# A change to a kernel

A Trainium2 kernel in raw Bass. Each change is traced through the code before it is run; then its result is given, and at the end why.

## The inputs

From the reference program:

~~~python
D_MODEL = 1024
BATCH = 1
SEQ = 256
DEPTH = 2
N_MIXERS = 2
N_POOL_GROUPS = 4
POOL_GROUP = D_MODEL // N_POOL_GROUPS
POOL_WINDOWS = (2, 4, 8, 16)
N_HEADS = 16
QK_NOPE = 64
QK_ROPE = 32
V_HEAD = 64
Q_LORA = D_MODEL // 4
KV_LORA = D_MODEL // 8
ROPE_THETA = 10000.0
D_FF = 11 * D_MODEL // 4
Q_BLOCK = 128
EPS = 1e-6
N_MOD = 9
N_POOL_LAYERS = (DEPTH + 1) // 2
N_MLA_LAYERS = DEPTH // 2
ATTN_SCALE = (QK_NOPE + QK_ROPE) ** -0.5
DEPTH_2 = 1
N_HEADS_A = 8
N_KV_HEADS_A = 2
HEAD_DIM_A = 64
IDX_HEADS = 8
IDX_DIM = 64
TOPK_MAX = 256
CONV_CH = 512
CONV_WIDTH = 31
N_MEM = 256
MEM_HEADS = 4
MEM_HEAD_DIM = 128
N_BRANCHES = 3
N_GROUPS = 4
EXPERTS_PER_GROUP = 8
N_EXPERTS = N_GROUPS * EXPERTS_PER_GROUP
TOP_K_INNER = 2
D_FF_EXPERT = 256
IN_COLS = sum(SPLIT_SIZES)
_drawn_inputs = setup_inputs
def setup_inputs(seed=0):
    out = dict(first_inputs(seed))
    for name, value in second_inputs(seed + 1).items():
        if name != "x":
            out[name + "_2"] = value
    return out
def setup_inputs(seed=0):
    import zlib
    import numpy as np
    out = dict(_drawn_inputs(seed))
    spreads = {}
    factors = {'pool_b': 2.883,
     'mla_q_norm': 4.269,
     'g_mix_2': 3.305,
     'b_gate_2': 8.0,
     'g_qa_2': 8.0,
     'g_ka_2': 8.0,
     'g_idx_k_2': 5.437,
     'conv_b_2': 8.0,
     'ln_g_2': 15.05,
     'ln_b_2': 37.712,
     'g_mem_2': 8.0,
     'g_qm_2': 8.0,
     'g_km_2': 8.0,
     'b_rg_2': 64.0,
     'b_re_2': 58.167,
     'g_ffn_2': 7.681}
    for name, (base, spread) in spreads.items():
        noise = np.random.default_rng([zlib.crc32(name.encode()), seed]).standard_normal(out[name].shape)
        drawn = base * np.exp(spread * noise) if base else spread * noise
        out[name] = __import__('jax').numpy.asarray(drawn.astype(out[name].dtype))
    for name, factor in factors.items():
        out[name] = (out[name] * factor).astype(out[name].dtype)
    return out
~~~

## The kernel

This version passes the check below. Parts that the changes do not touch are left out, as marked.

~~~python
from contextlib import ExitStack
import numpy as np
import concourse.bass as bass
from concourse import mybir
F32 = mybir.dt.float32
F32R = mybir.dt.float32r
I32 = mybir.dt.int32
AF = mybir.ActivationFunctionType
ALU = mybir.AluOpType
AX_X = mybir.AxisListType.X
P = 128
T = 2
S = 256
D = 1024
KD = D // P
EPS = 1e-6
CHUNK = 2048
# ... lines 18 to 26 stand in the diff
GATE0 = 2888
CONVW = 31
# ... lines 29 to 45 stand in the diff
        self.n, self.of, self.final = 0, {}, False
    def put(self, *name):
        self.n += 1
        if name:
            self.same(*name)
        return 1
    def same(self, *name):
        if self.final:
            assert self.of[name] == self.n, name
        else:
            assert name not in self.of, name
            self.of[name] = self.n
# ... lines 58 to 66 left out
class Engine:
    def __init__(self, e, sem, values, end):
        self.e, self.sem, self.values, self.end = e, sem, values, end
        self.top = {}
        self.unit_at = self.chunk_at = self.split_at = 0
        self.later, self.rate, self.after = Later(), 1.5, None
        self.holder = {}
    def wait_ge(self, sem, value):
        if value > self.top.get(sem.name, 0):
            self.e.wait_ge(sem, value)
            self.top[sem.name] = value
    def own(self):
        self.wait_ge(self.sem, self.values.n)
    def frees(self, bank, sem, values, *name):
        self.holder[bank] = (sem, values, name)
    def take(self, bank):
        if bank in self.holder:
            sem, values, name = self.holder[bank]
            self.wait_ge(sem, values(*name))
# ... lines 86 to 89 left out
class Later:
    def __init__(self):
        self.steps, self.left = [], 0.0
    def add(self, step, name=None):
        self.steps.append([step, next(step), name])
    def one(self):
        step, weight, name = self.steps[0]
        weight = next(step, None)
        if weight is None:
            self.steps.pop(0)
# ... lines 100 to 110 left out
def plan(I):
# ... lines 112 to 118 left out
    def wide(key, w, r0):
        v = w[r0:r0 + 256, :].rearrange("(k p) n -> p k n", p=P)
        chunks.append((key, [(v, 0)], 2, D, True))
    def ada(i, j):
        for k0 in (0, 4):
            rows(("ada", i, j), I["ada_w"][i], k0, 4, j * 512, 512, conv=False)
    def ffn(i, s):
        w = I["ffn_w_in"][i, s].rearrange("(k p) (g n) -> p k g n", p=P, g=2)
        for b in range(NFF):
            for k0 in (0, 4):
                pieces = [(w[:, k0:k0 + 4, g, b * 256:(b + 1) * 256], g * 256) for g in (0, 1)]
# ... lines 130 to 137 stand in the diff
    ffn(0, 0)
    for b in range(2):
        block(("kv",), I["w_mem_kv_2"][0], b * 512, 512)
    for a in ADA_POOL:
        ada(*a)
    chunks.append((("pw",), [(I["pool_w"][0].rearrange("g (k p) n -> p (g k) n", p=P), 0)], 8, 256, False))
    for a in ADA_GAP[0, 0]:
        ada(*a)
    ffn(0, 1)
    for a in ADA_GAP[0, 1]:
        ada(*a)
    ffn(1, 0)
    for a in ADA_GAP[1, 0]:
        ada(*a)
    block(("mi",), I["mla_w_in"][0], 0, 416)
    ada(*ADA_MLA[0])
    for nm in ("mla_w_uk", "mla_w_uv"):
        chunks.append(((nm,), [(I[nm].rearrange("a c h d -> c a (h d)"), 0)], 1, 1024, False))
# ... lines 156 to 165 stand in the diff
        block(("pj",), I["w_in_2"][0], c0, n)
    for g in (0, 2, 1):
        for c in range(2):
# ... lines 169 to 175 left out
    for _ in range(2):
# ... lines 177 to 186 left out
def build(nc, I, out_ap):
    ctx = ExitStack()
    with ctx:
        def sb(name, shape, dt=F32):
            return ctx.enter_context(nc.sbuf_tensor(name, shape, dt))
        def sem(name):
            return ctx.enter_context(nc.semaphore(name))
        pe_done, act_done, dve_done = sem("pe_done"), sem("act_done"), sem("dve_done")
        tp, ta, tv = Values(), Values(), Values()
        PS = ctx.enter_context(nc.psum_tensor("banks", [P, 8, 512], F32))
        PB = [PS[:, i, :] for i in range(8)]
        raw = [sb(f"raw{i}", [P, CHUNK]) for i in range(NRAW)]
        uh = [sb(f"uh{i}", [P, UNIT], F32R) for i in range(NUNIT)]
        ul = [sb(f"ul{i}", [P, UNIT], F32R) for i in range(NUNIT)]
        ident = sb("ident", [P, P])
        x = sb("x", [P, T, D])
        hh = sb("hh", [P, KD, S], F32R)
        hl = sb("hl", [P, KD, S], F32R)
        Gs = sb("Gs", [P, 3, D])
        G = [Gs[:, i, :] for i in range(3)]
        bh = sb("bh", [P, 4, S], F32R)
        bl = sb("bl", [P, 4, S], F32R)
        gT_h = [bh[:, 2 * i:2 * i + 2, :] for i in range(2)]
        gT_l = [bl[:, 2 * i:2 * i + 2, :] for i in range(2)]
        sg = sb("sg", [P, T, 256])
        ug = [sb(f"ug{i}", [P, T, 256]) for i in range(2)]
        full = sb("full", [P, 2, 512])
        ab = sb("ab", [P, 6, 2, KD])
        ngc = sb("ngc", [P, 96])
        cc = sb("cc", [P, 48])
        sc = sb("sc", [P, KD])
        st = sb("st", [P, 280])
        flag = st[:, 276:278].bitcast(I32)
        comb = Gs[:, 0, 0:64].rearrange("p (t n) -> p t n", t=T)
        AR = sb("arena", [P, ARENA])
# ... lines 222 to 227 stand in the diff
        lbh = lambda k, t: bh[:, k, t * P:(t + 1) * P]
        lbl = lambda k, t: bl[:, k, t * P:(t + 1) * P]
        def ypsum2(t):
            return PS[:, 2 * t:2 * t + 2, :].rearrange("p a b -> p (a b)")
        class Arena:
            def __init__(self, at=0):
                self.at = at
            def __call__(self, *shape):
                n = int(np.prod(shape))
                a = AR[:, self.at:self.at + n]
                self.at += n
                assert self.at <= ARENA, self.at
# ... lines 240 to 244 left out
        xn = Arena()(T, D)
        xf = xn.rearrange("p a b -> p (a b)")
# ... lines 247 to 252 stand in the diff
                 ("ln_g_2", 4), ("ln_b_2", 4), ("g_mem_2", 8))
        where, NSMALL = {}, 0
# ... lines 255 to 257 left out
        def col(nm, k):
            return cc[:, where[nm] + k:where[nm] + k + 1]
        A = Arena(XN_END)
        hp = A(KD, 272)
        sA, sB = A(2, 272), A(2, 272)
        zT = A(KD, S)
# ... lines 264 to 270 stand in the diff
        kr = A(T, 1536)
        vr = A(T, 1024)
        cqT = xf[:, 1024:1536].rearrange("p (a b) -> p a b", b=S)
        ckT = xf[:, 1536:1792]
        ropeC = A(2, T, 16)
        qk = [wide_bufs[0], wide_bufs[1]]
# ... lines 277 to 283 stand in the diff
        QK = A(T, 19, 64)
        V = A(T, 128)
# ... lines 286 to 294 left out
        pr6 = [wide_bufs[2], A(512)]
# ... lines 296 to 308 left out
        A = Arena(XN_END)
# ... lines 310 to 317 left out
        sel = [A(T, P) for _ in range(2)]
        selT = [A(264) for _ in range(2)]
        ysb = A(D)
        xo = A(T, D)
        gx = xn
        chunks, units, main_chunks = plan(I)
        main_units = sum(2 for c in chunks[:main_chunks] if c[4])
        unit_of = {}
# ... lines 326 to 331 stand in the diff
            landed.append(fills[m % NRAW])
        def take_unit(eng, key):
# ... lines 334 to 340 left out
        def take_raw(eng, key):
# ... lines 342 to 345 left out
            return m, raw[m % NRAW][:, 0:kk * n].rearrange("p (k n) -> p k n", n=n)
        def stream(sp, lo, hi):
            for m in range(lo, hi):
                if m >= NRAW:
                    if chunks[m - NRAW][4]:
                        sp.wait_ge(dve_done, tv("lo", unit_of[m - NRAW, 1]))
                    else:
                        sp.wait_ge(pe_done, tp("raw", m - NRAW))
                key, pieces, kk, n, conv = chunks[m]
                slot = raw[m % NRAW][:, 0:kk * n].rearrange("p (k n) -> p k n", n=n)
                for v, c0 in pieces:
                    sp.e.dma_start(slot[:, :, c0:c0 + v.shape[-1]], v).then_inc(ring[m % NRAW], 16)
        def may_split(eng, upto):
# ... lines 359 to 362 left out
            return m < NRAW or chunks[m - NRAW][4] or eng.chunk_at > m - NRAW
        def split_high(act, upto):
            while may_split(act, upto):
# ... lines 366 to 368 left out
                act.wait_ge(ring[m % NRAW], landed[m])
                if u >= NUNIT:
                    act.wait_ge(pe_done, tp("used", u - NUNIT))
                act.e.activation(uh[r][:, 0:w], raw[m % NRAW][:, h * w:(h + 1) * w], AF.Copy).then_inc(
# ... lines 373 to 440 left out
        def loaded(name):
            if name not in L:
                L[name] = sem(f"load_{name}")
            return L[name]
        def keep_busy(pe, b, n):
            pe.take(b)
            pe.wait_ge(loaded("ident"), 16)
            pe.wait_ge(loaded("sum4"), 16)
# ... lines 449 to 452 left out
        def idle(*weights):
            for w in weights:
                yield w
        def ada_parts_pe(pe, a, b):
            i, j = a
            r = i * 18 + j
            got = [take_raw(pe, ("ada", i, j)) for _ in range(2)]
            pe.wait_ge(loaded("ident"), 16)
            pe.wait_ge(loaded("ada_b"), 16)
            pe.take(b)
            pe.e.matmul(PB[b][0:32, :], ident[0:36, r:r + 1].to_broadcast([36, 32]), adab[0:36, :],
                        start=True, stop=False)
            pe.wait_ge(act_done, ta("sc"))
            for k in range(KD):
                m, w = got[k // 4]
                g = (k + 1) % 4
                pe.wait_ge(ring[m % NRAW], landed[m])
                mm = pe.e.matmul(PB[b][32 * g:32 * g + 32, :], sc[:, k:k + 1].to_broadcast([P, 32]), w[:, k % 4, :],
                                 start=(k < 3), stop=(k >= 4))
                if k % 4 == 3:
                    mm.then_inc(pe_done, tp.put("raw", m))
            tp.same("ada_p", a)
            pe.frees(b, act_done, ta, "ada_c", a)
        def ada_skip(eng, a):
            for _ in range(2):
                skip_raw(eng, ("ada",) + a)
        def ada_copy_act(act, a, b, buf):
            act.wait_ge(pe_done, tp("ada_p", a))
            act.own()
            act.e.activation(buf, PB[b], AF.Copy).then_inc(act_done, ta.put("ada_c", a))
        def ada_total_pe(pe, a, b, buf):
            pe.wait_ge(act_done, ta("ada_c", a))
            pe.wait_ge(loaded("sum4"), 16)
            pe.take(b)
            pe.e.matmul(PB[b], sum4[:, :], buf, start=True, stop=True).then_inc(pe_done, tp.put("ada_t", a))
            pe.frees(b, dve_done, tv, "ada_e", a)
        def ada_end_dve(dve, a, b):
            i, j = a
            s, kind, half = i * 3 + j // 6, (j // 2) % 3, j % 2
            dve.wait_ge(pe_done, tp("ada_t", a))
            if kind == 2:
                g = G[s % 3][:, half * 512:half * 512 + 512]
                dve.wait_ge(loaded(f"G{s}"), 16)
                dve.e.scalar_tensor_tensor(g, PB[b], 1.0, g, ALU.add, ALU.mult).then_inc(
                    dve_done, tv.put("ada_e", a))
                return
            d = full[:, 1, :].rearrange("p (a b) -> p a b", b=P)
            dst = ab[:, s, 1 - kind, half * 4:half * 4 + 4]
            dve.own()
            dve.e.tensor_tensor(d, PB[b].rearrange("p (a b) -> p a b", b=P),
                                ident[:, :].unsqueeze(1).to_broadcast([P, 4, P]), ALU.mult).then_inc(
# ... lines 504 to 510 left out
            tv.same("ada_e", a)
        def total_step_pe(pe, w, a, b, buf):
            yield w
            ada_total_pe(pe, a, b, buf)
# ... lines 515 to 530 stand in the diff
                act.later.add(idle(1.6, 1.6, 1.6))
        def gap_totals_pe(pe, pieces):
            for n, a in enumerate(pieces):
                pe.later.add(idle(1.6, 1.6))
                pe.later.add(total_step_pe(pe, 1.6, a, 7, spare[n]))
        def gap_totals_dve(dve, pieces):
            for n, a in enumerate(pieces):
                dve.later.add(idle(1.6, 1.6))
                dve.later.add(end_step_dve(dve, 1.6, a, 7))
        def rstd_dve(dve, q, dst, ss, n, weight=1.0):
            c = ss.shape[-1]
            v, r, a = st[:, 128:128 + c], st[:, 160:160 + c], st[:, 192:192 + c]
# ... lines 543 to 553 left out
        def rstd_act(act, q, c):
            act.wait_ge(dve_done, tv("v", q))
            act.e.activation(st[:, 160:160 + c], st[:, 128:128 + c], AF.Sqrt).then_inc(act_done, ta.put("root", q))
        def squares_act(act, dst, src, *name, junk=full[:, :, :].rearrange("p a b -> p (a b)")):
            act.own()
            act.e.activation(junk, src, AF.Square, accum_out=dst).then_inc(act_done, ta.put(*name))
# ... lines 560 to 564 left out
        def diag_dve(dve, q):
            dve.wait_ge(act_done, ta("xsq", q, 1))
            rstd_dve(dve, ("diag", q), st[:, 6:8], st[:, 4:6], D)
            dve.own()
            for t in range(T):
                dve.e.tensor_scalar(dgx[t], ident[:, :], st[:, 6 + t:7 + t], None, ALU.mult).then_inc(
                    dve_done, tv.put("dg", q, t))
        def turn_pe(pe, q, K, src, ready, bk=(4, 5, 6, 7), diag=False, last=("tl",), by=None):
            ready()
            pe.wait_ge(loaded("ident"), 16)
            for g in range(K // 2):
# ... lines 576 to 585 left out
                sem_, values = by or (dve_done, tv)
                pe.frees(b, sem_, values, last[0], q, g)
# ... lines 588 to 608 left out
        def low_dve(dve, q, g, dst_h, dst_l):
            dve.wait_ge(act_done, ta("th", q, g))
            dve.e.tensor_tensor(dst_l[:, 2 * g:2 * g + 2, :], full_parts(g), dst_h[:, 2 * g:2 * g + 2, :].bitcast(F32),
                                ALU.subtract).then_inc(dve_done, tv.put("tl", q, g))
# ... lines 613 to 625 left out
        def parts_ready(pe, q):
            return lambda k: pe.wait_ge(dve_done, tv("tl", q, k // 2))
        def pre_pe(pe, s, gap=()):
# ... lines 629 to 636 left out
        def pre_act(act, s, gap=(), first=False):
# ... lines 638 to 642 left out
        def pre_dve(dve, s, gap=(), first=False):
# ... lines 644 to 648 left out
        def post_act(act, s, *name):
            act.wait_ge(loaded("sum4"), 16)
            act.e.activation(st[:, 258:259], sum4[:, 0:1], AF.Sqrt).then_inc(act_done, ta.put())
# ... lines 652 to 656 left out
        def post_dve(dve, s, weight, *name):
            dve.wait_ge(pe_done, tp(*name))
            dve.own()
            dve.e.tensor_tensor(xn[:, 1, :], ypsum2(1), G[s % 3], ALU.mult).then_inc(dve_done, tv.put("mul", s, 1))
            dve.wait_ge(act_done, ta("sq", s, 0))
            dve.e.tensor_tensor(xn[:, 0, :], ypsum2(0), G[s % 3], ALU.mult).then_inc(dve_done, tv.put("mul", s, 0))
# ... lines 663 to 748 left out
        def nothing(b):
            return None
# ... lines 751 to 758 stand in the diff
            y_frees(pe, "x", q, 0)
            pe.later.flush()
# ... lines 761 to 771 stand in the diff
            act.later.flush()
# ... lines 773 to 780 stand in the diff
            dve.later.flush()
        def gap_parts_pe(pe, pieces):
            for n, a in enumerate(pieces):
                ada_parts_pe(pe, a, 6 + n)
        def gap_skip(eng, pieces):
            for a in pieces:
                ada_skip(eng, a)
        START_BUFS = [full[:, 0, :]] + wide_bufs
        x_junk = AR[:, XN_END + 2 * D:XN_END + 3 * D]
        def start_pe(pe):
            pe.wait_ge(loaded("ident"), 16)
            pe.wait_ge(loaded("c"), 16)
            pe.e.transpose(PB[7][:, 0:8], stk0, ident[0:8, 0:8]).then_inc(pe_done, tp.put("cT"))
            pe.wait_ge(loaded("norm_g"), 16)
            pe.e.transpose(PB[6][:, 0:96], stk1, ident[0:96, 0:96]).then_inc(pe_done, tp.put("ngT"))
            pe.frees(6, dve_done, tv, "ngc")
            for n, a in enumerate(ADA_ORDER[:4]):
                ada_parts_pe(pe, a, n)
            for n, a in enumerate(ADA_ORDER[:4]):
                ada_total_pe(pe, a, n, START_BUFS[n])
            pe.wait_ge(loaded("small"), 16 * len(SMALL))
            pe.e.transpose(PB[7][:, 0:NSMALL], stk2[0:NSMALL, :], ident[0:NSMALL, 0:NSMALL]).then_inc(
                pe_done, tp.put("smallT"))
            pe.frees(7, dve_done, tv, "cc")
        def start_act(act):
            act.wait_ge(pe_done, tp("cT"))
            act.e.activation(sc[:, :], PB[7][:, 0:8], AF.Silu).then_inc(act_done, ta.put("sc"))
            diag_act(act, 0, lambda t: act.wait_ge(loaded(f"x{t}"), 16), junk=x_junk)
            for n, a in enumerate(ADA_ORDER[:4]):
                ada_skip(act, a)
                ada_copy_act(act, a, n, START_BUFS[n])
            split_high(act, 1)
        def start_dve(dve):
            dve.wait_ge(pe_done, tp("ngT"))
            dve.e.tensor_copy(ngc[:, :], PB[6][:, 0:96]).then_inc(dve_done, tv.put("ngc"))
            dve.wait_ge(loaded("ident"), 16)
            diag_dve(dve, 0)
            for n, a in enumerate(ADA_ORDER[:4]):
                ada_skip(dve, a)
                ada_end_dve(dve, a, n)
# ... lines 821 to 834 stand in the diff
            yield 0.7
        def mem_norm_dve(dve):
# ... lines 837 to 839 left out
            dve.wait_ge(act_done, ta("memsq"))
            rstd_dve(dve, "mem", st[:, 10:12], st[:, 8:10], D)
            for t in range(T):
                yield 0.7
                dve.own()
                dve.e.tensor_scalar(mrow[:, t, :], mrow[:, t, :], st[:, 10 + t:11 + t], None, ALU.mult).then_inc(
                    dve_done, tv.put("mem", t))
        MEM_STEPS = (0.5, 0.5, 1.0, 0.7, 0.7)
        def kv_pe(pe):
            turn_pe(pe, "mem", KD, lambda t, k: mrow[:, t, k * P:(k + 1) * P],
                    lambda: pe.wait_ge(dve_done, tv("mem", 1)), last=("tf",))
            ready = parts_ready(pe, "mem")
            linear(pe, ("kv",), KD, lh, ll, ready, [[4], [5]], done=("k",))
            linear(pe, ("kv",), KD, lh, ll, ready, [[6], [7]], done=("v",))
            for t in range(T):
                pe.frees(4 + t, act_done, ta, "k", t)
                pe.frees(6 + t, act_done, ta, "v", t)
        def kv_act(act):
            scaled_act(act, "mem", KD, hh)
            act.wait_ge(dve_done, tv("tl", "mem", 3))
            post_act(act, 0, "out", 0, NFF - 1)
# ... lines 861 to 868 left out
                act.e.activation(VM[:, t, :], PB[6 + t], AF.Copy).then_inc(act_done, ta.put("v", t))
        def kv_dve(dve):
# ... lines 871 to 879 stand in the diff
            for n, a in enumerate(ADA_POOL):
                ada_parts_pe(pe, a, POOL_BANKS[n])
            m, w = take_raw(pe, ("pw",))
            pe.wait_ge(loaded("pool"), 48)
# ... lines 884 to 890 stand in the diff
                        pe.take(b)
                    pe.e.matmul(PB[b][:, c0:c0 + 256], sum4[0:1, :], pbb[0:1, g * 256:g * 256 + 256],
                                start=True, stop=False)
                    pe.wait_ge(dve_done, tv("z", g))
                    pe.wait_ge(ring[m % NRAW], landed[m])
                    for k in range(2):
                        mm = pe.e.matmul(PB[b][:, c0:c0 + 256], zT[:, 2 * g + k, t * P:(t + 1) * P], w[:, 2 * g + k, :],
                                         start=False, stop=(k == 1))
            mm.then_inc(pe_done, tp.put("raw", m))
            tp.same("pool")
            for t in range(T):
                for h in range(2):
                    pe.frees(YB[t][h], dve_done, tv, "yp", t, h)
            gap_parts_pe(pe, ADA_GAP[0, 0])
# ... lines 905 to 911 stand in the diff
            act.e.activation(st[:, 258:259], sum4[:, 0:1], AF.Sqrt).then_inc(act_done, ta.put())
            for t in range(T):
                act.wait_ge(dve_done, tv("yp", t, 1))
                squares_act(act, st[:, 4 + t:5 + t], xn[:, t, :], "sq", 1, t)
            rstd_act(act, ("post", 1), T)
        def pool_dve(dve):
            for g in range(4):
                dve.wait_ge(pe_done, tp("T", 1, g))
                dve.own()
                for k in range(2):
                    kk = 2 * g + k
                    dve.e.tensor_scalar(hp[:, kk, 8:264], bank_parts(g)[:, k, :], ab[:, 1, 0, kk:kk + 1],
                                        ab[:, 1, 1, kk:kk + 1], ALU.mult, ALU.add).then_inc(dve_done, tv.put())
                tv.same("tf", 1, g)
            for a in ADA_POOL:
                ada_skip(dve, a)
            skip_raw(dve, ("pw",))
            dve.wait_ge(loaded("pool"), 48)
            for g in range(4):
                src, n = hp[:, 2 * g:2 * g + 2, :], 272
# ... lines 932 to 940 left out
                z = zT[:, 2 * g:2 * g + 2, :]
# ... lines 942 to 945 left out
                dve.e.tensor_tensor(z, z, hp[:, 2 * g:2 * g + 2, 8:264], ALU.subtract).then_inc(
# ... lines 947 to 952 left out
            for t in range(T):
                for h in range(2):
                    dve.e.tensor_tensor(xn[:, t, h * 512:(h + 1) * 512], PB[YB[t][h]], psb[:, h * 512:(h + 1) * 512],
                                        ALU.mult).then_inc(dve_done, tv.put("yp", t, h))
            for t in range(T):
                dve.wait_ge(act_done, ta("sq", 1, t))
                dve.own()
                dve.e.tensor_tensor(xn[:, t, :], xn[:, t, :], G[1], ALU.mult).then_inc(dve_done, tv.put())
# ... lines 961 to 1069 left out
        def heads_dve(dve, A, extra=None):
# ... lines 1071 to 1108 left out
        def mla_pe(pe):
# ... lines 1110 to 1125 left out
            for n, nm in enumerate(("mla_w_uk", "mla_w_uv")):
                m, w = take_raw(pe, (nm,))
                pe.wait_ge(ring[m % NRAW], landed[m])
                for t in range(T):
                    for c in range(2):
                        b = YB[t][c]
                        pe.take(b)
                        mm = pe.e.matmul(PB[b][:, :], ckT[:, t * P:(t + 1) * P], w[:, 0, c * 512:(c + 1) * 512],
                                         start=True, stop=True)
                        if (t, c) == (1, 1):
                            mm.then_inc(pe_done, tp.put("raw", m))
                            tp.same("kv", n, t, c)
                        else:
                            mm.then_inc(pe_done, tp.put("kv", n, t, c))
                        pe.frees(b, act_done, ta, "kv", n, t, c)
            pe.later.flush()
            wq = [take_raw(pe, ("uq",)) for _ in range(2)]
            for t in range(T):
                for c in range(3):
                    b = QB[t][c]
                    pe.take(b)
                    for k in range(2):
                        m, w = wq[k]
                        pe.wait_ge(ring[m % NRAW], landed[m])
# ... lines 1150 to 1152 left out
                    if c == 1:
                        pe.frees(b, dve_done, tv, "q", t, c)
                    else:
# ... lines 1156 to 1172 stand in the diff
            ada_skip(act, ADA_MLA[0])
            for t in range(T):
                act.wait_ge(dve_done, tv("lat", t))
                for c, (a, n) in enumerate(LAT):
                    squares_act(act, st[:, 10 + 2 * c + t:11 + 2 * c + t], lat[:, t, a:a + n], "latsq", t, c,
# ... lines 1178 to 1184 stand in the diff
                    for c in range(2):
                        src = PB[YB[t][c]]
                        act.wait_ge(pe_done, tp("kv", n, t, c))
# ... lines 1188 to 1195 left out
                skip_raw(act, ("uq",))
            for t in range(T):
                for c in (0, 2):
# ... lines 1199 to 1212 stand in the diff
            units_dve(dve, ("mi",), KD)
            ada_skip(dve, ADA_MLA[0])
# ... lines 1215 to 1218 left out
            rstd_dve(dve, "cq", st[:, 16:18], st[:, 10:12], 256)
            rstd_dve(dve, "ck", st[:, 18:20], st[:, 12:14], 128)
            dve.own()
            for t in range(T):
                for c, (a, n) in enumerate(LAT):
                    dve.e.tensor_scalar(lat[:, t, a:a + n], lat[:, t, a:a + n], st[:, 16 + 2 * c + t:17 + 2 * c + t],
                                        None, ALU.mult).then_inc(dve_done, tv.put())
                tv.same("latn", t)
# ... lines 1227 to 1234 left out
            dve.wait_ge(loaded("rope16"), 16)
# ... lines 1236 to 1244 left out
            for t in range(T):
                dve.wait_ge(pe_done, tp("q", t, 1))
                dve.e.tensor_copy(qr[:, t, 512:1024], PB[QB[t][1]]).then_inc(dve_done, tv.put("q", t, 1))
# ... lines 1248 to 1261 stand in the diff
        QA = Heads("qa", 8, 64, 64, lambda h, t: QK[:, t, h, :], lambda h, t: QK[:, t, 8 + h, :], 4,
                   lambda c, h: V[:, c, h * 64:(h + 1) * 64],
# ... lines 1264 to 1272 left out
        def norm_weights(nh, hd, gains):
            out = [nh * hd * 2.1e-3] * T + [1.5]
            for t in range(T):
                out += [nh * hd * 1.1e-3] + [n * hd * 1.1e-3 for _, n, _ in gains]
# ... lines 1277 to 1281 left out
        def norm_idle(q):
            return idle(*norm_weights(*NORMS[q][1:]))
# ... lines 1284 to 1292 left out
        def norm_dve(dve, q, ready):
# ... lines 1294 to 1305 left out
            for t in range(T):
# ... lines 1307 to 1310 left out
                for a, n, g in gains:
                    yield n * hd * 1.1e-3
                    dve.wait_ge(loaded("gains"), 16 * 5)
# ... lines 1314 to 1316 left out
        def rope_steps_dve(dve, key, a, n, ready):
            for t in range(T):
                yield n * 0.22
                dve.wait_ge(loaded("rope32"), 16)
# ... lines 1321 to 1377 left out
        def index_dve(dve):
# ... lines 1379 to 1394 left out
            dve.wait_ge(loaded("cap"), 16)
# ... lines 1396 to 1431 left out
        def taps_act(act, taps, n):
            for i, (k, j) in taps.some(n):
# ... lines 1434 to 1436 left out
                act.e.activation(dg[i % 8], ident[:, :], AF.Copy, scale=cw[:, k, j:j + 1]).then_inc(
# ... lines 1438 to 1447 left out
        def gates_pe(pe, g, c):
            j = 2 * g + c
            pe.wait_ge(loaded("b_gate"), 16)
# ... lines 1451 to 1482 left out
        def mix_pe(pe):
# ... lines 1484 to 1486 left out
            def conv_turn():
                pe.wait_ge(loaded("conv_w"), 16)
# ... lines 1489 to 1630 left out
        def mix_dve(dve):
# ... lines 1632 to 1639 left out
            for n in range(len(PROJ)):
                units_dve(dve, ("pj",), KD, mid=conv_weights if n == 3 else None)
                if n == 1:
                    for t in range(T):
                        dve.wait_ge(act_done, ta("pj", 1, t))
                        dve.e.tensor_tensor(ca[:, t, :], ca[:, t, :], full[:, t, :], ALU.mult).then_inc(
# ... lines 1646 to 1674 left out
            for t in range(T):
# ... lines 1676 to 1680 left out
                dve.e.tensor_copy(st[:, 50 + t:51 + t], s2[:, 1:2]).then_inc(dve_done, tv.put())
# ... lines 1682 to 1716 left out
        def route_pe(pe):
# ... lines 1718 to 1730 left out
            pe.wait_ge(loaded("moe"), 16 * 7)
# ... lines 1732 to 1771 left out
        def route_dve(dve):
            dve.wait_ge(act_done, ta("xsq", "moe", 1))
            rstd_dve(dve, ("diag", "moe"), st[:, 6:8], st[:, 4:6], D)
            dve.own()
            dve.wait_ge(loaded("g_ffn"), 16)
# ... lines 1777 to 1782 left out
            dve.wait_ge(loaded("moe"), 16 * 7)
# ... lines 1784 to 2076 left out
        def tensor(e):
            pe = Engine(e, pe_done, tp, main_units)
            start_pe(pe)
            sub_ffn_pe(pe, 0, 0, between=lambda b: pe.later.add(idle(*MEM_STEPS)) if b == 5 else None)
            kv_pe(pe)
            pool_pe(pe)
            sub_ffn_pe(pe, 0, 1, gap=ADA_GAP[0, 0])
            gap_parts_pe(pe, ADA_GAP[0, 1])
# ... lines 2085 to 2091 stand in the diff
            with pe.e.If(too_many(pe)):
                dense_pe(pe)
            assert pe.chunk_at == len(chunks)
        def scalar(e):
            act = Engine(e, act_done, ta, main_units)
            act.e.dma_start(stk1, I["norm_g"].rearrange("i m (k p) -> (i m k) p", p=P)).then_inc(loaded("norm_g"), 16)
            for t in range(T):
                act.e.dma_start(x[:, t, :], I["x"][0, t * P:(t + 1) * P, :]).then_inc(loaded(f"x{t}"), 16)
            start_act(act)
            sub_ffn_act(act, 0, 0, between=lambda b: act.later.add(mem_norm_act(act)) if b == 5 else None, first=True)
            kv_act(act)
            pool_act(act)
            sub_ffn_act(act, 0, 1, gap=ADA_GAP[0, 0])
            gap_skip(act, ADA_GAP[0, 1])
            post_act(act, 2, "out", 2, NFF - 1)
            sub_ffn_act(act, 1, 0, gap=ADA_GAP[0, 1])
# ... lines 2108 to 2114 stand in the diff
            experts_act(act)
            with act.e.If(too_many(act)):
                dense_act(act)
        def vector(e):
            dve = Engine(e, dve_done, tv, main_units)
            start_dve(dve)
            sub_ffn_dve(dve, 0, 0, between=lambda b: dve.later.add(mem_norm_dve(dve)) if b == 5 else None, first=True)
            kv_dve(dve)
            pool_dve(dve)
            sub_ffn_dve(dve, 0, 1, gap=ADA_GAP[0, 0])
            gap_skip(dve, ADA_GAP[0, 1])
            post_dve(dve, 2, 0.5, "out", 2, NFF - 1)
            sub_ffn_dve(dve, 1, 0, gap=ADA_GAP[0, 1])
# ... lines 2128 to 2134 stand in the diff
            experts_dve(dve)
            with dve.e.If(too_many(dve)):
                dense_dve(dve)
        def gpsimd(e):
            pool = Engine(e, None, None, 0)
            def load(name, dst, src):
                pool.e.dma_start(dst, src).then_inc(loaded(name), 16)
            def gate_norm(s):
# ... lines 2143 to 2160 stand in the diff
            for i, nm in enumerate(("g_qa_2", "g_ka_2", "g_idx_k_2")):
                load("gains", gqk[:, i:i + 1, :], I[nm].unsqueeze(0).to_broadcast([P, 1, 64]))
            for i, nm in enumerate(("g_qm_2", "g_km_2")):
                load("gains", gqm[:, i, :], I[nm].to_broadcast([P, 128]))
            load("rope32", rp32, I["rope32_c"].rearrange("p (a t d) -> p a t d", a=2, t=2))
            load("cap", mask, I["cap_c"].rearrange("p (t n) -> p t n", n=S))
            load("b_gate", adab[0:6, :], I["b_gate_2"].rearrange("a (j n) -> (a j) n", n=512))
            pool.wait_ge(pe_done, tp("T", "mix", 3))
            load("conv_w", cwr, I["conv_w_2"][0].rearrange("j a n -> j (a n)"))
# ... lines 2170 to 2172 left out
            load("g_ffn", grow, I["g_ffn_2"].to_broadcast([P, D]))
            pool.wait_ge(dve_done, tv("x", 6, 1))
            load("moe", wr[:, :, 0:4], I["w_rg_2"][0].rearrange("(k p) n -> p k n", p=P))
            load("moe", wr[:, :, 4:36], I["w_re_2"][0].rearrange("(k p) n -> p k n", p=P))
            load("moe", rbias[:, 0:4], I["b_rg_2"].to_broadcast([P, 4]))
            load("moe", rbias[:, 4:36], I["b_re_2"].to_broadcast([P, 32]))
            load("moe", tie, I["tie_c"].to_broadcast([P, 8]))
            load("moe", tri, I["tri_c"].rearrange("p (a b) -> p a b", b=P))
            load("moe", iota, I["iota_c"].to_broadcast([P, P]))
        def sync(e):
            sp = Engine(e, None, None, 0)
            sp.e.dma_start(stk0, I["c"].rearrange("a (k p) -> (a k) p", p=P)).then_inc(loaded("c"), 16)
            sp.e.dma_start(ident[:, :], I["ident_c"]).then_inc(loaded("ident"), 16)
            sp.e.dma_start(adab[0:36, :], I["ada_b"].rearrange("i (j n) -> (i j) n", n=512)).then_inc(loaded("ada_b"), 16)
            sp.e.dma_start(sum4[:, :], I["sum4_c"]).then_inc(loaded("sum4"), 16)
            stream(sp, 0, main_chunks)
            for t in range(T):
                sp.wait_ge(dve_done, tv("xo", 3, t, 1))
                sp.e.dma_start(out_ap[0, t * P:(t + 1) * P, :], xo[:, t, :]).then_inc(loaded("out"), 16)
            sp.wait_ge(loaded("out"), 32)
            with sp.e.If(too_many(sp)):
                dense_start(sp)
                stream(sp, main_chunks, len(chunks))
                for t in range(T):
                    sp.wait_ge(dve_done, tv("x", "dense", t))
                    sp.e.dma_start(out_ap[0, t * P:(t + 1) * P, :], x[:, t, :]).then_inc(loaded("out"), 16)
                sp.wait_ge(loaded("out"), 64)
        for program in (tensor, scalar, vector, gpsimd, sync):
            program(Blank())
        for values in (tp, ta, tv):
# ... lines 2203 to 2252 left out
~~~

## The check

Each version is built for the chip and then run in the instruction-level simulator with its race detector on. The run must end, and the outputs must be finite and agree with the reference within bounds. A version can fail by a data race, a semaphore race, a deadlock, NaN or inf, wrong values, a read of memory that it has not written, or a refusal by the build. The simulator fills memory that was never written with NaN and refuses most reads of bytes that still belong to an earlier tile. The race detector takes semaphore waits and drains, with what follows from them, as order. Queue order serves between TensorE's matmuls and transposes, except in the row-tile case below; on another engine it does not order a compute instruction's write after an earlier compute instruction's read, whatever the distance. It also counts as data races, when nothing orders them, two engines on one PSUM bank and 32-partition quadrant, reads included; two matmuls from different row tiles of one tiling mode into one bank and quadrant; and two Pool instructions in which different Q7 cores both read or both write the same 16 partitions, the cores being counted from each operand's start partition. A wait on an engine's compute instruction covers its earlier compute instructions. Most reads of SBUF or PSUM bytes last written under another tensor's name are refused, padding included.

## Change 1, to the kernel above

~~~diff
--- before.py
+++ after.py
@@ -18,9 +18,10 @@
 UNIT = 1024
 NRAW = 6
 NUNIT = 6
+NADA = 3
 NFF = 11
 PE_TAPS = 12
-ARENA = 11460
+ARENA = 11332
 NEG = -1e30
 MARK = -3e38
 PROJ = [(1352, 512), (1864, 512), (1280, 72), (768, 512), (0, 512), (512, 256), (2376, 512)]
@@ -29,17 +30,17 @@
 YB = [[0, 1], [2, 3]]
 AB = [4, 5]
 ADA_ORDER = [(i, j) for i in range(2) for j in range(18)]
+_left = ADA_ORDER[4:]
 ADA_AT, ADA_GAP = {}, {}
-_left = ADA_ORDER[4:]
-for _i, _s, _n, _g in ((0, 0, 11, 3), (0, 1, 6, 2), (1, 0, 2, 2)):
-    for _b in range(_n):
-        ADA_AT[(_i, _s, _b if _n > 6 else _b + 2)] = _left.pop(0)
-    if _g == 3:
-        ADA_POOL = [_left.pop(0) for _ in range(3)]
-        ADA_GAP[0, 0] = [_left.pop(0) for _ in range(2)]
-    else:
-        ADA_GAP[_i, _s] = [_left.pop(0) for _ in range(2)]
-ADA_MLA = [_left.pop(0) for _ in range(4)]
+ADA_AT.update({(0, 0, _b): _left.pop(0) for _b in range(8)})
+ADA_POOL = [_left.pop(0) for _ in range(4)]
+ADA_GAP[0, 0] = [_left.pop(0) for _ in range(2)]
+ADA_AT.update({(0, 1, _b): _left.pop(0) for _b in range(8)})
+ADA_GAP[0, 1] = [_left.pop(0) for _ in range(2)]
+ADA_AT.update({(1, 0, _b): _left.pop(0) for _b in range(2, 5)})
+ADA_GAP[1, 0] = [_left.pop(0) for _ in range(2)]
+ADA_MLA = [_left.pop(0) for _ in range(3)]
+ADA_DVE = list(ADA_AT.values())
 assert not _left
 class Values:
     def __init__(self):
@@ -130,8 +131,6 @@
                 chunks.append((("fi", i, s, b), pieces, 4, 512, True))
             if b:
                 wide(("fo", i, s, b - 1), I["ffn_w_out"][i, s], (b - 1) * 256)
-            if (i, s, b) in ADA_AT:
-                ada(*ADA_AT[i, s, b])
         wide(("fo", i, s, NFF - 1), I["ffn_w_out"][i, s], (NFF - 1) * 256)
     for a in ADA_ORDER[:4]:
         ada(*a)
@@ -156,10 +155,9 @@
     for k in range(2):
         v = I["mla_w_uq"][0].rearrange("(k p) h d -> p k (h d)", p=P)[:, k:k + 1, :]
         chunks.append((("uq",), [(v, 0)], 1, 1536, False))
-    ada(*ADA_MLA[1])
     for k in range(4):
         wide(("mo",), I["mla_w_o"][0], k * 256)
-    for a in ADA_MLA[2:]:
+    for a in ADA_MLA[1:]:
         ada(*a)
     ffn(1, 1)
     for c0, n in PROJ:
@@ -222,6 +220,7 @@
         adab = sb("adab", [P, 512])
         kvm = sb("kvm", [P, 2, T, 512])
         sum4 = sb("sum4", [P, P])
+        ones = sb("ones", [P, P])
         flat2 = lambda a: a.rearrange("p a b -> p (a b)")
         lh = lambda k, t: hh[:, k, t * P:(t + 1) * P]
         ll = lambda k, t: hl[:, k, t * P:(t + 1) * P]
@@ -247,6 +246,10 @@
         XN_END = T * D
         dgx = [xn[:, 0, t * P:(t + 1) * P] for t in range(T)]
         spare = [AR[:, XN_END + n * 512:XN_END + n * 512 + 512] for n in range(2)]
+        spare_wide = AR[:, XN_END:XN_END + D]
+        ada_raw = [AR[:, XN_END + 1024 + n * CHUNK:XN_END + 1024 + (n + 1) * CHUNK].rearrange("p (k n) -> p k n", n=512)
+                   for n in range(NADA)]
+        acc = [AR[:, XN_END + 7168 + n * 512:XN_END + 7680 + n * 512] for n in range(2)]
         wide_bufs = [flat2(ug[0][:, :, :]), flat2(ug[1][:, :, :]), flat2(sg[:, :, :])]
         stk0, stk1, stk2 = G[2][0:8, 256:384], G[2][0:96, 0:128], G[2][0:48, 128:256]
         SMALL = (("mla_q_norm", 2), ("mla_kv_norm", 1), ("g_mix_2", 8), ("conv_b_2", 4),
@@ -264,7 +267,7 @@
         rc = A(4, S)
         pbb = A(D)
         psb = A(D)
-        mrow = zT.rearrange("p (a b) c -> p a (b c)", a=T)
+        mrow = xn
         A = Arena(XN_END)
         lat = xf[:, 0:832].rearrange("p (a b) -> p a b", b=416)
         qr = A(T, 1536)
@@ -277,7 +280,6 @@
         pr4 = [wide_bufs[2], A(512)]
         tmp4 = [qk[0], pr4[0]]
         pT4 = [G[0][:, 0:512], G[0][:, 512:1024]]
-        ada_bufs = [full[:, 0, :], A(512)]
         krv = kr.rearrange("p t (h d) -> p t h d", d=96)
         qrv = qr.rearrange("p t (h d) -> p t h d", d=96)
         A = Arena(XN_END)
@@ -326,6 +328,7 @@
         for u, (m, h, kk, n) in enumerate(units):
             unit_of[m, h] = u
         ring = [sem(f"ring{i}") for i in range(NRAW)]
+        ada_ring = [sem(f"ada_ring{i}") for i in range(NADA)]
         landed, fills = [], [0] * NRAW
         for m, c in enumerate(chunks):
             fills[m % NRAW] += 16 * len(c[1])
@@ -515,16 +518,51 @@
         def end_step_dve(dve, w, a, b):
             yield w
             ada_end_dve(dve, a, b)
-        def ada_pe(pe, a, b=7, buf=full[:, 0, :]):
-            ada_parts_pe(pe, a, b)
-            pe.later.add(total_step_pe(pe, 1.3, a, b, buf))
-        def ada_act(act, a, b=7, buf=full[:, 0, :]):
-            ada_skip(act, a)
-            ada_copy_act(act, a, b, buf)
-            act.later.add(idle(1.3))
-        def ada_dve(dve, a, b=7):
-            ada_skip(dve, a)
-            dve.later.add(end_step_dve(dve, 1.3, a, b))
+        def ada_load_pool(pool, n, c):
+            m = 2 * n + c
+            i, j = ADA_DVE[n]
+            if m >= NADA:
+                pool.wait_ge(dve_done, tv("ada_h", m - NADA))
+            v = I["ada_w"][i].rearrange("(k p) n -> p k n", p=P)[:, 4 * c:4 * c + 4, j * 512:(j + 1) * 512]
+            pool.e.dma_start(ada_raw[m % NADA], v).then_inc(ada_ring[m % NADA], 16)
+        def ada_loads_pool(pool, i, s):
+            for b in range(NFF):
+                if (i, s, b) in ADA_AT:
+                    for c in range(2):
+                        ada_load_pool(pool, ADA_DVE.index(ADA_AT[i, s, b]), c)
+        SUM_STEPS = (0.75,) * 9
+        def ada_sums_dve(dve, a):
+            n, r = ADA_DVE.index(a), a[0] * 18 + a[1]
+            buf = acc[n % 2]
+            for k in range(KD):
+                yield 0.75
+                m = 2 * n + k // 4
+                w = ada_raw[m % NADA][:, k % 4, :]
+                dve.wait_ge(ada_ring[m % NADA], 16 * (m // NADA + 1))
+                if k == 0:
+                    dve.wait_ge(act_done, ta("sc"))
+                    if n >= 2:
+                        dve.wait_ge(pe_done, tp("ada_t", ADA_DVE[n - 2]))
+                    dve.e.tensor_scalar(buf, w, sc[:, 0:1], None, ALU.mult).then_inc(dve_done, tv.put())
+                else:
+                    dve.own()
+                    dve.e.scalar_tensor_tensor(buf, w, sc[:, k:k + 1], buf, ALU.mult, ALU.add).then_inc(
+                        dve_done, tv.put())
+                if k % 4 == 3:
+                    tv.same("ada_h", m)
+            yield 0.75
+            dve.wait_ge(loaded("ident"), 16)
+            dve.wait_ge(loaded("ada_b"), 16)
+            dve.own()
+            dve.e.scalar_tensor_tensor(buf[0:36, :], adab[0:36, :], ident[0:36, r:r + 1], buf[0:36, :], ALU.mult,
+                                       ALU.add).then_inc(dve_done, tv.put("ada_s", a))
+        def ada_sum_pe(pe, w, a, b):
+            yield w
+            pe.wait_ge(dve_done, tv("ada_s", a))
+            pe.take(b)
+            pe.e.matmul(PB[b], ones[:, :], acc[ADA_DVE.index(a) % 2], start=True, stop=True).then_inc(
+                pe_done, tp.put("ada_t", a))
+            pe.frees(b, dve_done, tv, "ada_e", a)
         def gap_copies_act(act, pieces):
             for n, a in enumerate(pieces):
                 ada_copy_act(act, a, 6 + n, spare[n])
@@ -751,8 +789,10 @@
         def sub_ffn_pe(pe, i, s, gap=(), between=nothing):
             q = i * 3 + 2 * s
             def side(b):
+                if (i, s, b - 1) in ADA_AT:
+                    pe.later.add(ada_sum_pe(pe, 1.3, ADA_AT[i, s, b - 1], 7))
                 if (i, s, b) in ADA_AT:
-                    ada_pe(pe, ADA_AT[i, s, b])
+                    pe.later.add(idle(*SUM_STEPS))
                 between(b)
             pre_pe(pe, q, gap)
             ffn_pe(pe, q, NFF, up_key(i, s), down_key(i, s), parts_ready(pe, q), side)
@@ -761,11 +801,10 @@
         def sub_ffn_act(act, i, s, gap=(), between=nothing, first=False):
             q = i * 3 + 2 * s
             def side(b):
+                if (i, s, b - 1) in ADA_AT:
+                    act.later.add(idle(1.3))
                 if (i, s, b) in ADA_AT:
-                    act.wait_ge(dve_done, tv("tl", q, 3))
-                    if b and (i, s, b - 1) in ADA_AT:
-                        act.wait_ge(pe_done, tp("ada_t", ADA_AT[i, s, b - 1]))
-                    ada_act(act, ADA_AT[i, s, b])
+                    act.later.add(idle(*SUM_STEPS))
                 between(b)
             pre_act(act, q, gap, first)
             ffn_act(act, q, NFF, up_key(i, s), down_key(i, s), side)
@@ -773,8 +812,10 @@
         def sub_ffn_dve(dve, i, s, gap=(), between=nothing, first=False):
             q = i * 3 + 2 * s
             def side(b):
+                if (i, s, b - 1) in ADA_AT:
+                    dve.later.add(end_step_dve(dve, 1.3, ADA_AT[i, s, b - 1], 7))
                 if (i, s, b) in ADA_AT:
-                    ada_dve(dve, ADA_AT[i, s, b])
+                    dve.later.add(ada_sums_dve(dve, ADA_AT[i, s, b]))
                 between(b)
             pre_dve(dve, q, gap, first)
             ffn_dve(dve, q, NFF, up_key(i, s), down_key(i, s), side)
@@ -821,14 +862,14 @@
             split_low(dve, 1)
             dve.wait_ge(pe_done, tp("smallT"))
             dve.e.tensor_copy(cc[:, 0:NSMALL], PB[7][:, 0:NSMALL]).then_inc(dve_done, tv.put("cc"))
-            dve.e.memset(hp[:, :, 0:8], 0.0).then_inc(dve_done, tv.put())
-            dve.e.memset(hp[:, :, 264:272], 0.0).then_inc(dve_done, tv.put())
+            dve.e.memset(ones[:, :], 1.0).then_inc(dve_done, tv.put("ones"))
+        mem_junk = spare_wide
         def mem_norm_act(act):
             yield 0.5
             act.wait_ge(loaded("mem"), 16)
-            squares_act(act, st[:, 8:9], mrow[:, 0, :], junk=hp[:, 0:4, 8:264])
+            squares_act(act, st[:, 8:9], mrow[:, 0, :], junk=mem_junk)
             yield 0.5
-            squares_act(act, st[:, 9:10], mrow[:, 1, :], "memsq", junk=hp[:, 0:4, 8:264])
+            squares_act(act, st[:, 9:10], mrow[:, 1, :], "memsq", junk=mem_junk)
             yield 1.0
             rstd_act(act, "mem", T)
             yield 0.7
@@ -871,9 +912,11 @@
             scaled_dve(dve, "mem", KD, hh, hl, lambda k: col("g_mem_2", k), lambda k: 0.0)
             post_dve(dve, 0, 0.5, "out", 0, NFF - 1)
             diag_dve(dve, 1)
+            dve.e.memset(hp[:, :, 0:8], 0.0).then_inc(dve_done, tv.put())
+            dve.e.memset(hp[:, :, 264:272], 0.0).then_inc(dve_done, tv.put())
             units_dve(dve, ("kv",), KD)
             units_dve(dve, ("kv",), KD)
-        POOL_BANKS = (4, 5, 7)
+        POOL_BANKS = (4, 5, 7, 6)
         def pool_pe(pe):
             turn_pe(pe, 1, KD, lambda t, k: x[:, t, k * P:(k + 1) * P], lambda: pe.wait_ge(dve_done, tv("dg", 1, 1)),
                     bk=(0, 1, 2, 3), diag=True, last=("tf",))
@@ -884,7 +927,7 @@
             for g in range(4):
                 if g == 2:
                     for n, a in enumerate(ADA_POOL):
-                        ada_total_pe(pe, a, POOL_BANKS[n], wide_bufs[n])
+                        ada_total_pe(pe, a, POOL_BANKS[n], START_BUFS[n])
                 for t in range(T):
                     b, c0 = YB[t][g // 2], (g % 2) * 256
                     if g % 2 == 0:
@@ -905,7 +948,7 @@
         def pool_act(act):
             for n, a in enumerate(ADA_POOL):
                 ada_skip(act, a)
-                ada_copy_act(act, a, POOL_BANKS[n], wide_bufs[n])
+                ada_copy_act(act, a, POOL_BANKS[n], START_BUFS[n])
             skip_raw(act, ("pw",))
             gap_skip(act, ADA_GAP[0, 0])
             act.wait_ge(loaded("sum4"), 16)
@@ -1156,17 +1199,15 @@
                         pe.frees(b, act_done, ta, "q", t, c)
             for m, w in wq:
                 tp.same("raw", m)
-            ada_parts_pe(pe, ADA_MLA[1], 3)
             pe.later.add(heads_pe(pe, MLA, lambda: pe.wait_ge(dve_done, tv("qrope", 1))))
             pe.later.flush()
             keep_busy(pe, AB[1], 9)
             turn_pe(pe, "mo", KD, xn_part, lambda: pe.wait_ge(dve_done, tv("o", "mla", 1, 1)))
             keep_busy(pe, 0, 9)
-            for n in range(2):
-                pe.later.add(total_step_pe(pe, 1.3, ADA_MLA[n], 7, ada_bufs[n]))
+            pe.later.add(total_step_pe(pe, 1.3, ADA_MLA[0], 7, full[:, 0, :]))
             linear(pe, ("mo",), KD, lh, ll, parts_ready(pe, "mo"), YB, done=("mo",))
             y_frees(pe, "x", 4, 0)
-            gap_parts_pe(pe, ADA_MLA[2:])
+            gap_parts_pe(pe, ADA_MLA[1:])
         def mla_act(act):
             pre_act(act, 4, ADA_GAP[1, 0])
             units_act(act, ("mi",), KD)
@@ -1178,7 +1219,7 @@
                                 junk=full[:, 1, 0:n])
             rstd_act(act, "cq", T)
             rstd_act(act, "ck", T)
-            ada_copy_act(act, ADA_MLA[0], 1, ada_bufs[0])
+            ada_copy_act(act, ADA_MLA[0], 1, full[:, 0, :])
             for n, nm in enumerate(("mla_w_uk", "mla_w_uv")):
                 skip_raw(act, (nm,))
                 for t in range(T):
@@ -1199,14 +1240,12 @@
                     act.wait_ge(pe_done, tp("q", t, c))
                     act.e.activation(qr[:, t, c * 512:(c + 1) * 512], PB[QB[t][c]], AF.Copy).then_inc(
                         act_done, ta.put("q", t, c))
-            ada_skip(act, ADA_MLA[1])
-            ada_copy_act(act, ADA_MLA[1], 3, ada_bufs[1])
             act.later.add(heads_act(act, MLA))
             act.later.flush()
             plain_act(act, "mo", KD, hh)
-            act.later.add(idle(1.3, 1.3))
+            act.later.add(idle(1.3))
             units_act(act, ("mo",), KD)
-            gap_skip(act, ADA_MLA[2:])
+            gap_skip(act, ADA_MLA[1:])
             post_act(act, 4, "mo")
         def mla_dve(dve):
             pre_dve(dve, 4, ADA_GAP[1, 0])
@@ -1248,14 +1287,12 @@
                 dve.wait_ge(act_done, ta("q", t, 2))
                 rope_dve(dve, qrv[:, t, :, 64:96], 16, 16, ropeC[:, 0, t, :], ropeC[:, 1, t, :], tmp4)
                 tv.same("qrope", t)
-            ada_skip(dve, ADA_MLA[1])
             dve.later.add(heads_dve(dve, MLA))
             dve.later.flush()
             plain_dve(dve, "mo", KD, hh, hl)
-            for n in range(2):
-                dve.later.add(end_step_dve(dve, 1.3, ADA_MLA[n], 7))
+            dve.later.add(end_step_dve(dve, 1.3, ADA_MLA[0], 7))
             units_dve(dve, ("mo",), KD)
-            gap_skip(dve, ADA_MLA[2:])
+            gap_skip(dve, ADA_MLA[1:])
             post_dve(dve, 4, 1.0, "mo")
         PAIRS = [(1, 3), (0, 2)]
         f64 = lambda a: a.rearrange("p (h d) -> p h d", d=64)
@@ -2085,7 +2122,7 @@
             sub_ffn_pe(pe, 1, 0, gap=ADA_GAP[0, 1])
             gap_parts_pe(pe, ADA_GAP[1, 0])
             mla_pe(pe)
-            sub_ffn_pe(pe, 1, 1, gap=ADA_MLA[2:])
+            sub_ffn_pe(pe, 1, 1, gap=ADA_MLA[1:])
             mix_pe(pe)
             route_pe(pe)
             experts_pe(pe)
@@ -2108,7 +2145,7 @@
             gap_skip(act, ADA_GAP[1, 0])
             post_act(act, 3, "out", 3, NFF - 1)
             mla_act(act)
-            sub_ffn_act(act, 1, 1, gap=ADA_MLA[2:])
+            sub_ffn_act(act, 1, 1, gap=ADA_MLA[1:])
             post_act(act, 5, "out", 5, NFF - 1)
             mix_act(act)
             route_act(act)
@@ -2128,7 +2165,7 @@
             gap_skip(dve, ADA_GAP[1, 0])
             post_dve(dve, 3, 0.5, "out", 3, NFF - 1)
             mla_dve(dve)
-            sub_ffn_dve(dve, 1, 1, gap=ADA_MLA[2:])
+            sub_ffn_dve(dve, 1, 1, gap=ADA_MLA[1:])
             post_dve(dve, 5, 0.5, "out", 5, NFF - 1)
             mix_dve(dve)
             route_dve(dve)
@@ -2143,18 +2180,33 @@
                 load(f"G{s}", G[s % 3], I["norm_g"][s // 3, 2 * (s % 3) + 1:2 * (s % 3) + 2, :].to_broadcast([P, D]))
             for nm, rows in SMALL:
                 load("small", stk2[where[nm]:where[nm] + rows, :], I[nm].rearrange("a (k p) -> (a k) p", p=P))
+            pool.wait_ge(ring[7 % NRAW], landed[7])
             gate_norm(0)
+            pool.wait_ge(act_done, ta("xsq", 0, 1))
+            for c in range(2):
+                ada_load_pool(pool, 0, c)
+            pool.wait_ge(pe_done, tp("T", 0, 3))
+            load("mem", mrow, I["mem_2"][0].rearrange("(t p) n -> p t n", p=P))
             gate_norm(1)
+            pool.wait_ge(dve_done, tv("cc"))
+            gate_norm(2)
+            for n in range(1, 8):
+                for c in range(2):
+                    ada_load_pool(pool, n, c)
+            pool.wait_ge(dve_done, tv("ada_e", ADA_DVE[7]))
             load("pool", rc, I["rc_c"].rearrange("g n -> (g n)").unsqueeze(0).to_broadcast([P, 4 * S])
                  .rearrange("p (g n) -> p g n", n=S))
             load("pool", pbb[0:1, :], I["pool_b"].rearrange("a g n -> a (g n)"))
             load("pool", psb, I["pool_scale"].to_broadcast([P, D]))
-            pool.wait_ge(dve_done, tv("cc"))
-            gate_norm(2)
-            load("mem", mrow, I["mem_2"][0].rearrange("(t p) n -> p t n", p=P))
-            for s in (3, 4, 5):
-                pool.wait_ge(dve_done, tv("x", s - 3, 1))
-                gate_norm(s)
+            pool.wait_ge(dve_done, tv("x", 0, 1))
+            gate_norm(3)
+            pool.wait_ge(dve_done, tv("yp", 1, 1))
+            ada_loads_pool(pool, 0, 1)
+            pool.wait_ge(dve_done, tv("x", 1, 1))
+            gate_norm(4)
+            pool.wait_ge(dve_done, tv("x", 2, 1))
+            gate_norm(5)
+            ada_loads_pool(pool, 1, 0)
             pool.wait_ge(dve_done, tv("x", 3, 1))
             load("rope16", ropeC, I["rope16_c"].rearrange("p (a t d) -> p a t d", a=2, t=2))
             pool.wait_ge(dve_done, tv("x", 5, 1))
~~~

### Trace

1. The diff in order.
   - Constants: `NADA = 3`, `ARENA` from 11460 to 11332, and the 36 ada pieces are dealt out again with `ADA_DVE` added.
   - `plan` drops the ada chunks inside the ffn blocks and the second mla piece.
   - New buffers: `ones`, `ada_raw`, `acc`, `spare_wide`. `mrow` moves from `zT` to `xn`, `ada_bufs` goes, and `ada_ring` semaphores appear.
   - `ada_pe/act/dve` become Pool loads, DVE sums and one PE matmul into bank 7.
   - The three `side` functions change.
   - The `hp` memsets move to `kv_dve`; `ones` is set in `start_dve`; the mem junk moves.
   - The pool phase has four pieces on banks 4, 5, 7, 6 with `START_BUFS`.
   - mla has one piece fewer, and the gap slices become `ADA_MLA[1:]`.
   - The Pool queue order is rewritten.

2. Does the deal use all pieces, each in time? 4 + 8 + 4 + 2 + 8 + 2 + 3 + 2 + 3 = 36. Blocks 0 to 7 of (0,0) take j=4..11, so s=1 is ready before the pool turn. POOL takes j=12..15 (s=2 shift and scale), GAP[0,0] takes 16 and 17. For i=1: j=0..7 in (0,1), 8 and 9 in its gap, 10..12 in (1,0), 13 and 14 in its gap, 15 in mla, 16 and 17 in the last gap. Each shift or scale precedes its layer, and each gate precedes its post step.

3. Does the raw chunk order still match its takers? The printed plan gives POOL ×4, `pw`, gap, and after `uq` goes straight to `mo`, then `ADA_MLA[1:]`. PE, ACT and DVE each lose the same take or skip. They match.

4. Arena offsets from XN_END=2048, relative: `hp` 0..2176, `sA/sB` to 3264, `zT` to 5312, `rc` to 6336, `pbb` to 7360, `psb` to 8384. `spare_wide` is 0..1024, `ada_raw` 1024..3072, 3072..5120, 5120..7168, and `acc` 7168..8192. The end, 10240, is inside 11332. The old mla layout ended at 2048+8192+64+512+512=11328, and loses 512. `ones` adds 128 words and the arena gives back 128, so total SBUF is unchanged. Whether the unprinted layouts fit 11332 is not visible.

5. First loads. Slot 0 covers `x_junk` at 2048..3072. Pool waits `act_done` for `("xsq", 0, 1)`, after both junk writes. Closed. The wait `ring[7 % NRAW], landed[7]` is ring 1 after two fills. Chunk 13 cannot be issued before chunk 7 is consumed, so the total is not met by another fill. Chunks 0 to 7 need only loads issued elsewhere, and `small` is issued before this wait. No cycle.

6. `mem` into `xn`: `dgx` is read by the diagonal turn. Pool waits `tp("T", 0, 3)`, which follows the DVE writes too. ACT waits `loaded("mem")`, DVE scales after `memsq`, and PE waits `tv("mem", 1)`. `post_dve` writes `xn` only after `scaled_dve`, whose low parts follow the mem transposes. Ordered.

7. Slot recycling: m=0,1,2 have no wait. m=3 waits `ada_h` 0 and lands in slot 0, value 16·2=32. m=15 waits `ada_h` 12 and has value 96. n=8 starts with m=16, slot 1, value 96, after `ada_h` 13. The last, m=37, is slot 1, value 16·13=208, after `ada_h` 34. Each slot has its own semaphore with one DMA in flight, as the Trainium skill's DMA page asks for.

8. The sum. k=0 has no `own()`, but for n>=2 it waits `ada_t` of n-2, and that matmul waited for `ada_s`. Thus the old `acc` writes and the PE read are both ordered. k=1..7 each call `own()`, which the skill's VectorE page makes necessary for a same-engine read after write. `sc`, `ident` and `adab` are waited for. The bias step over 36 partitions adds `adab[p]*ident[p, r]`, which sums to `adab[r]`. The ones matmul sums 128 partitions into every row. The value is right.

9. Does PE read `ones` before it is written? PE waits for `ada_s`, a later DVE instruction than the memset; the wait covers it. Bank 7 is taken first, and freed by `ada_e`.

10. Can the mirrored queues deadlock? PE adds the sum of b-1 (1.3), then nine idles. DVE adds the end of b-1 (1.3), then `ada_sums_dve`, which yields 8+1=9 times at 0.75. ACT adds 1.3 and nine. Weights are identical, and the mem steps follow in the same place. At b=0 only sums enter; at b=8 only the matmul and end step of piece 7. DVE n=2 needs `ada_t` of n=0, queued on PE a block earlier. The unprinted stepping code is shared by all three. No cycle appears.

11. Handover to pool. `hp` memsets overlap slot 0 and the mem junk. They follow `diag_dve(dve, 1)`, which waits `("xsq", 1, 1)` on ACT and calls `own()` after all raw reads. `rc`, `pbb`, `psb` are loaded after `ada_e` of piece 7, hence after its `ada_t` and `ada_h` 15.

12. Handover back. `ada_loads_pool(pool, 0, 1)` overwrites 1024..7168 after `yp 1 1`. That DVE instruction reads the finished pool banks, after PE read `zT` and `pbb`; the wait itself is in unprinted lines. `acc[0]` overlaps `psb`, read by DVE; the `own()` before the `G[1]` multiply separates it. Gap copies use 0..1024, clear of `ada_raw`.

13. Gates: piece (1,4) needs `G3`, loaded after `x 0 1`. (1,10) needs `G4`, loaded after `x 1 1`, past the `G[1]` reads. Pool reaches it once DVE has released m=28, in the (0,1) ffn. `G5` comes before the last loads. The (1,0) loads finish before mla writes `qr`, because DVE consumes them.

14. `START_BUFS[0]` is `full[:, 0, :]` in the pool phase. ACT earlier waited `("tl", "mem", 3)`, so DVE has read it. The PE total precedes `pool`, and the later square junk waits `yp`. Bank 6 is taken from `("v", 0)`, then by total and gap through `take`. The removed ACT waits for `tl` and `ada_t` guarded ACT copies into `full`, which are gone too.

15. Forecast: no certain fault is found. The riskiest new access is the Pool DMA into `ada_raw` over pool-phase buffers, closed by `pool.wait_ge(dve_done, tv("yp", 1, 1))`. Residual doubt lies in the unprinted stepping and arena lines; a pass is expected.

Verdict before the run: it passes the check (chance of passing: 80 in 100).

### Result

The version passed the check. It also gave the right result on a Trainium2 chip.

## Why change 1 passed

A near version deadlocked:

~~~text
DeadlockException: Deadlock detected!
simulate(): machine quiescent with 47 timeline(s) still parked — deadlock:
  core 0 I-10527: parked on SemWait { wait: SyncWait { sync_type: semaphore, id: 102, ant_name: Some("dve_done"), wait_mode: sem_ge_imm, wait_value: Some(162), wait_reg: None }, receive_overhead_ns: 8 }
  core 0 I-13688: parked on SemWait { wait: SyncWait { sync_type: semaphore, id: 101, ant_name: Some("act_done"), wait_mode: sem_ge_imm, wait_value: Some(73), wait_reg: None }, receive_overhead_ns: 7 }
[cut]
~~~

From that version to this one:

~~~diff
--- before.py
+++ after.py
@@ -531,4 +531,5 @@
                     for c in range(2):
                         ada_load_pool(pool, ADA_DVE.index(ADA_AT[i, s, b]), c)
+        SUM_STEPS = (0.75,) * 9
         def ada_sums_dve(dve, a):
             n, r = ADA_DVE.index(a), a[0] * 18 + a[1]
@@ -791,4 +792,6 @@
                 if (i, s, b - 1) in ADA_AT:
                     pe.later.add(ada_sum_pe(pe, 1.3, ADA_AT[i, s, b - 1], 7))
+                if (i, s, b) in ADA_AT:
+                    pe.later.add(idle(*SUM_STEPS))
                 between(b)
             pre_pe(pe, q, gap)
@@ -799,4 +802,8 @@
             q = i * 3 + 2 * s
             def side(b):
+                if (i, s, b - 1) in ADA_AT:
+                    act.later.add(idle(1.3))
+                if (i, s, b) in ADA_AT:
+                    act.later.add(idle(*SUM_STEPS))
                 between(b)
             pre_act(act, q, gap, first)
~~~

The place where it could most easily have broken is the order of side work. `ada_sum_pe` waits for `tv("ada_s", a)`. DVE signals that only after eight products and the bias step, which are doled out between its block work as nine yields of 0.75. DVE's later sums and block work in turn wait for PE and ACT. The three `later` lists must therefore advance in step.

`SUM_STEPS = (0.75,) * 9` keeps them level. PE and ACT add `idle(*SUM_STEPS)` where DVE adds `ada_sums_dve`, and ACT adds `idle(1.3)` against the matmul and end steps.

The near version lacks exactly these lines. PE then had the 1.3 step but not the nine idles against the sums, and ACT had neither. ACT could reach `rstd_act` in `mem_norm_act`, and its wait on DVE, ahead of main work (its next `split_high`) that DVE needed before finishing the sum queued in front of its own mem steps. The simulator reports a quiescent machine with 47 parked timelines, among them waits for `dve_done` at 162 and `act_done` at 73. The printed part gives instruction numbers but neither the engines nor what those instructions do, so the exact pair of waits is likely rather than shown; that the missing placeholders cause the deadlock is shown, since nothing else differs.

The rule comes from the code: each engine runs its own list in order, so a wait must not precede work that its producer needs. The passing version also ran correctly on the chip.

The trace in hindsight. The forecast was right. Step 10 decided it: it matched 1.3 and nine 0.75 steps on all three engines, and the near version's deadlock shows that this equality matters. The recounts hold: 19 pieces give m up to 37, whose ring value is 208; the sum has nine yields; the old mla layout ends at 11328. Step 10 rested partly on the left-out bodies of `Later` and on the unprinted block code, and steps 4 and 12 on left-out layouts and waits. The pass settles those doubts for this version. Step 15 called the Pool DMA over pool-phase buffers the riskiest access; the near run points to the step matching instead. That DMA's ordering has no failing run against it.

To carry over. When side work moves to another engine in a kernel that doles it out by weighted steps, check that every engine's list gets the same weights at the same block, placeholders included, so that no engine waits ahead of work its producer needs.
